# A change to a kernel

A Trainium2 kernel in Tile. Each change is traced through the code before it is run; then its result is given, and at the end why.

## The inputs

From the reference program:

~~~python
D_MODEL = 2048
BATCH = 1
SEQ = 256
DEPTH = 2
N_MEM = 256
NUM_MIXERS = 2
N_A = (DEPTH + 1) // 2
N_B = DEPTH // 2
MIX_WIDTH = (3 * D_MODEL) // 4
XA_HEADS = 4
XA_WIDTH = D_MODEL - MIX_WIDTH
XA_DIM = XA_WIDTH // XA_HEADS
HGRN_HEAD_DIM = 128
HGRN_HEADS = MIX_WIDTH // HGRN_HEAD_DIM
GLA_HEADS = 4
GLA_KEY_WIDTH = MIX_WIDTH // 2
GLA_DK = GLA_KEY_WIDTH // GLA_HEADS
GLA_DV = MIX_WIDTH // GLA_HEADS
GLA_GATE_RANK = 16
GLA_GATE_NORMALIZER = 16.0
CHUNK = 64
D_FF = ((8 * D_MODEL // 3 + 255) // 256) * 256
EPS = 1e-6
HGRN_IN = 4 * MIX_WIDTH + XA_WIDTH
GLA_IN = 2 * GLA_KEY_WIDTH + 2 * MIX_WIDTH + GLA_GATE_RANK + XA_WIDTH
kernel_name = "hgrn2_gla_interleaved_memxattn_trunk"
_drawn_inputs = setup_inputs
def setup_inputs(seed: int = 0) -> dict:
    key = jax.random.key(seed)
    ks = jax.random.split(key, 20)
    f32 = jnp.float32
    def nrm(k, shape, scale):
        return jax.random.normal(k, shape, f32) * scale
    def gain(k, shape):
        return 1.0 + 0.02 * jax.random.normal(k, shape, f32)
    return {
        "x": jax.random.normal(ks[0], (BATCH, SEQ, D_MODEL), f32),
        "mem": jax.random.normal(ks[1], (BATCH, N_MEM, D_MODEL), f32),
        "norm_mix": gain(ks[2], (DEPTH, D_MODEL)),
        "norm_ffn": gain(ks[3], (DEPTH, D_MODEL)),
        "norm_mem": gain(ks[4], (D_MODEL,)),
        "norm_final": gain(ks[5], (D_MODEL,)),
        "hgrn_w_in": nrm(ks[6], (N_A, D_MODEL, HGRN_IN), D_MODEL ** -0.5),
        "hgrn_lb_logits": nrm(ks[7], (N_A, MIX_WIDTH), 0.5),
        "hgrn_onorm": gain(ks[8], (N_A, HGRN_HEAD_DIM)),
        "gla_w_in": nrm(ks[9], (N_B, D_MODEL, GLA_IN), D_MODEL ** -0.5),
        "gla_w_gk": nrm(ks[10], (N_B, GLA_GATE_RANK, GLA_KEY_WIDTH), GLA_GATE_RANK ** -0.5),
        "gla_b_gk": nrm(ks[11], (N_B, GLA_KEY_WIDTH), 0.01),
        "gla_onorm": gain(ks[12], (N_B, GLA_DV)),
        "w_mem_kv": nrm(ks[13], (DEPTH, D_MODEL, 2 * XA_WIDTH), D_MODEL ** -0.5),
        "w_out": nrm(ks[14], (DEPTH, D_MODEL, D_MODEL), D_MODEL ** -0.5),
        "w_gate_up": nrm(ks[15], (DEPTH, D_MODEL, 2 * D_FF), D_MODEL ** -0.5),
        "w_down": nrm(ks[16], (DEPTH, D_FF, D_MODEL), D_FF ** -0.5),
    }
def setup_inputs(seed=0):
    import zlib
    import numpy as np
    out = dict(_drawn_inputs(seed))
    spreads = {}
    factors = {'norm_ffn': 2.727,
     'norm_mem': 8.0,
     'norm_final': 7.528,
     'hgrn_onorm': 4.132,
     'gla_b_gk': 25.355,
     'gla_onorm': 40.937}
    for name, (base, spread) in spreads.items():
        noise = np.random.default_rng([zlib.crc32(name.encode()), seed]).standard_normal(out[name].shape)
        drawn = base * np.exp(spread * noise) if base else spread * noise
        out[name] = __import__('jax').numpy.asarray(drawn.astype(out[name].dtype))
    for name, factor in factors.items():
        out[name] = (out[name] * factor).astype(out[name].dtype)
    return out
~~~

## The kernel

This version passes the check below. Parts that the changes do not touch are left out, as marked.

~~~python
from contextlib import ExitStack
import numpy as np
import concourse.bass as bass
import concourse.tile as tile
from concourse import mybir
from concourse._compat import with_exitstack
F32 = mybir.dt.float32
F32R = mybir.dt.float32r
BF16 = mybir.dt.bfloat16
U8 = mybir.dt.uint8
AF = mybir.ActivationFunctionType
ALU = mybir.AluOpType
AX = mybir.AxisListType
P = 128
T = 256
NT = T // P
D = 2048
KT = D // P
NQ = KT // 4
MIX = 1536
XA = 512
XH = 4
DFF = 5632
GR = 16
DK = 192
DV = 384
# ... lines 27 to 31 left out
def trunk_kernel(ctx: ExitStack, tc: tile.TileContext, x, mem, norm_mix, norm_ffn, norm_mem,
# ... lines 33 to 35 left out
    const = ctx.enter_context(tc.tile_pool(name="const", bufs=1))
    wts = ctx.enter_context(tc.tile_pool(name="wts", bufs=1))
    away = ctx.enter_context(tc.tile_pool(name="away", bufs=1, space=bass.MemoryType.DRAM))
    opp = ctx.enter_context(tc.tile_pool(name="opp", bufs=8))
    work = ctx.enter_context(tc.tile_pool(name="work", bufs=1))
    small = ctx.enter_context(tc.tile_pool(name="small", bufs=4))
    psum = ctx.enter_context(tc.tile_pool(name="psum", bufs=8, space=bass.MemoryType.PSUM))
# ... lines 43 to 49 left out
    for q, tg in enumerate(("F", "K", "Q", "sc")):
        mtok.append(work.tile([P, NT, 512], F32, tag=tg, name=f"mtok{q}"))
# ... lines 52 to 54 left out
    mrow = work.tile([P, P], F32, tag="T", name="mrow")
    nc.gpsimd.memset(mrow, 0.0)
    nc.sync.dma_start(out=mrow[0:KT, :], in_=norm_mem.rearrange("(k p) -> k p", p=P))
    prow = work.tile([P, P], F32, tag="scx", name="prow")
# ... lines 59 to 84 left out
    def load_params():
# ... lines 86 to 97 left out
        maskf = work.tile([P, NT, len(LEVELS) + 1, 64], F32, tag="Q", name="maskf")
# ... lines 99 to 130 left out
    pe, ve, ac = Engine(nc.tensor), Engine(nc.vector), Engine(nc.scalar)
    def here():
        return [(e, e.last) for e in (ve, ac)]
# ... lines 134 to 137 left out
    waiting = []
    def due(key, work):
        waiting.append((key, len(waiting), work))
        waiting.sort(key=lambda w: w[0])
# ... lines 142 to 150 left out
    def square_sum(src, acc, name):
        junk = work.tile([P, 512], BF16, tag="junk", name=f"junk_{name}")
        ac.activation(out=junk[:, 0:src.shape[1]], in_=src, func=AF.Square, accum_out=acc)
    class Quad:
# ... lines 155 to 159 left out
        def put(self, k, n, ps, gain=None):
            ho = self.h[:, k:k + n, :].rearrange("p k t -> p (k t)")
            lo = self.l[:, k:k + n, :].rearrange("p k t -> p (k t)")
            if gain is None:
                ac.activation(out=ho, in_=ps, func=AF.Copy)
                ve.tensor_tensor(out=lo, in0=ps, in1=ho.bitcast(F32), op=ALU.subtract)
            else:
                ac.activation(out=ho, in_=ps, func=AF.Copy, scale=gain)
# ... lines 168 to 177 left out
    def turns(ps, srcs, by=None):
# ... lines 179 to 181 left out
    def make_quad(quad, src, gains, same=False, parts=range(2), back=False):
# ... lines 183 to 191 left out
    def later(*pieces):
        pending.extend(pieces)
# ... lines 194 to 203 left out
    def side(shape, name):
        return wts.tile(shape, F32, tag="parts", name=name, bufs=6)
    def new_raw():
        i = n_w[0]
        n_w[0] += 1
        return i, wts.tile([P, 4, 512], F32, tag="raw", name=f"raw{i}", bufs=3)
    def split(src, name, by=2, turned=False, between=None):
        if isinstance(src, list):
            both = wts.tile([P, 2, 2, 512], F32R, tag="parts", name=f"parts{name}", bufs=6)
            for k in (1, 0):
                hi = both[:, 0, k:k + 1, :]
                ac.activation(out=hi, in_=src[k], func=AF.Copy, scale=-1.0)
# ... lines 216 to 221 left out
        if n == 1:
            both = wts.tile([P, 2, 1, 512], F32R, tag="part", name=f"parts{name}", bufs=2)
        else:
            both = wts.tile([P, 2, 2, 512], F32R, tag="parts", name=f"parts{name}", bufs=6)
        for k in range(0, n, by):
            j = min(k + by, n)
            if turned:
                hi = both[:, 0, k:j, 0:m]
                ac.activation(out=hi, in_=src[:, k:j, :], func=AF.Copy, scale=-1.0)
# ... lines 231 to 233 left out
            ac.copy(out=both[:, 0, k:j, 0:m], in_=src[:, k:j, :])
            low = (nc.gpsimd if free_port else ve).tensor_tensor(
                out=both[:, 1, k:j, 0:m], in0=src[:, k:j, :], in1=both[:, 0, k:j, 0:m].bitcast(F32), op=ALU.subtract)
            if free_port:
                tc.add_manual_dep(low.ins, free_port.pop(0), mybir.DependencyInfo(
# ... lines 239 to 241 left out
        i, raw = new_raw()
# ... lines 243 to 247 left out
    def project(quads, order, w, c0, n, name, parts=None, prep=None, by_tile=None, onto=None, key=None):
        parts = parts or [(0, n)]
        ps = [[mm_ps(f"{name}_{i}_{t}") for t in range(NT)] for i in range(len(parts))]
        if by_tile is None:
            groups = [([qi], range(NT)) for qi in range(len(order))]
        else:
            groups = [(range(len(order)), [t]) for t in range(NT)]
        got = {}
        for qis, ts in groups:
            for qi in qis:
                q = order[qi]
                if prep:
                    prep(q)
                if qi not in got:
                    got[qi] = weights(w, 4 * q, 4, c0, n)
                    if key is not None:
                        mark(key + qi)
                if onto and qi == 0:
                    for t in ts:
                        ac.copy(out=ps[0][t], in_=onto(t))
                for k, (hi, lo) in enumerate(got[qi]):
                    if key is None and (k == 2 or (k == 0 and qi > 0)):
                        step()
                    first = qi == 0 and k == 0 and not onto
                    last = qi == len(order) - 1 and k == 3
                    for t in ts:
                        xh, xl = quads[q].x(k, t)
                        for i, (o, m) in enumerate(parts):
                            acc = ps[i][t][:, 0:m]
                            free = dict(skip_group_check=True) if onto else {}
                            pe.matmul(acc, xh, hi[:, o:o + m], start=first, stop=False, **free)
                            pe.matmul(acc, xh, lo[:, o:o + m], start=False, stop=False, **free)
                            pe.matmul(acc, xl, hi[:, o:o + m], start=False, stop=last, **free)
            if by_tile is not None:
                by_tile(ts[0], ps[0][ts[0]])
        return ps if len(parts) > 1 else ps[0]
    PAIRS = "SSSSSOSB"
    HOMES = (("hq", "hq"),) * 4 + (("F", "K"), ("T", "sc"), ("Q", None), ("v", "gate"))
    FACTORS = {"S": ("x10", "x00", "x01", "x11", "s", "d0", "u", "z"), "O": ("x10", "x00", "x01", "x11", "d0", "d1"),
               "B": ("x10", "x00", "x01", "x11", "s", "d0", "u", "z", "d1")}
    class Forms:
        def __init__(self, p, name):
# ... lines 290 to 293 left out
            if tl is None:
                both = work.tile([P, 2, n, P], F32R, tag=th, name=f"{name}hl")
                self.h, self.l = both[:, 0], both[:, 1]
            else:
                pool = opp if th == "hq" else work
# ... lines 299 to 304 left out
        def put(self, ps, gains):
            g = work.tile([P, 8, P], F32, tag="stg", name=f"{self.name}g", bufs=2)
            for k in range(2):
                ac.activation(out=g[:, 2 * k:2 * k + 2, :], in_=ps[:, 2 * k * P:(2 * k + 2) * P].rearrange(
                    "p (a t) -> p a t", t=P), func=AF.Copy, scale=gains[k])
            tt = ve.tensor_tensor
            def parts(i, j, n):
                ac.copy(out=self.h[:, i:i + n, :], in_=g[:, j:j + n, :])
# ... lines 313 to 328 left out
    def load_apart(w, p, c1):
        both = work.tile([P, 1, 512], F32, tag="scx", name=f"T{n_w[0]}_{p}")
# ... lines 331 to 334 left out
    def load_pair(raw, w, p, c0, c1, n, kind, fed):
# ... lines 336 to 341 left out
        if kind == "S" and fed:
            rows = column(w, p, c1, n)
            if fed is True:
# ... lines 345 to 347 left out
        if kind == "S" and fed:
# ... lines 349 to 351 left out
    def seven(i, raw, fed, between=None, b00=None, ahead=None):
        n = raw.shape[2]
        tt = ve.tensor_tensor
        apart = fed if fed and fed is not True else None
# ... lines 356 to 362 left out
        if not fed:
            tt(out=raw[:, 1, :], in0=raw[:, 1, :], in1=raw[:, 2, :], op=ALU.add)
        if fed and begun:
# ... lines 366 to 369 left out
        if not (fed and begun):
# ... lines 371 to 386 left out
    class Pair:
        MORE = ("s", "d0", "u", "z")
        def __init__(self, name, more):
            self.main = opp.tile([P, 2, 4, P], F32R, tag="hq", name=f"{name}x")
# ... lines 391 to 399 left out
        def put(self, ps, gains):
            v = ps.rearrange("p (a t) -> p a t", t=P)
            if self.more is None:
                for k in range(2):
                    a = slice(2 * k, 2 * k + 2)
                    ac.activation(out=self.main[:, 0, a, :], in_=v[:, a, :], func=AF.Copy, scale=gains[k])
# ... lines 406 to 408 left out
            g = work.tile([P, 8, P], F32, tag="stg", name=f"{self.name}g", bufs=2)
            for k in range(2):
                a = slice(2 * k, 2 * k + 2)
                ac.activation(out=g[:, a, :], in_=v[:, a, :], func=AF.Copy, scale=gains[k])
            further(g)
            for part, j in ((self.main, 0), (self.more, 4)):
                ac.copy(out=part[:, 0], in_=g[:, j:j + 4, :])
                ve.tensor_tensor(out=part[:, 1], in0=g[:, j:j + 4, :], in1=part[:, 0].bitcast(F32), op=ALU.subtract)
    class Pairs:
        def __init__(self, a, b):
            self.pairs = a, b
        def x(self, k, t):
            return self.pairs[k // 2].x(k % 2, t)
    class More:
        def __init__(self, quad, j, tag, name):
            self.x = lambda k, t: quad.x(2 * j + k, t)
            a = slice(2 * j, 2 * j + 2)
            g = work.tile([P, 8, P], F32, tag="stg", name=f"{name}g", bufs=2)
# ... lines 427 to 429 left out
            self.more = (opp if tag == "hq" else work).tile([P, 2, 4, P], F32R, tag=tag, name=f"{name}m")
            ac.copy(out=self.more[:, 0], in_=g[:, 4:8, :])
# ... lines 432 to 440 left out
    def project_two(pairs, plan, w, c0, c1, n, name, give, view=lambda ps: ps, onto=None, prep=None, behind=None,
                    base=0, fed=True):
# ... lines 443 to 461 left out
        def early():
            l, r = give()
            out.extend((l(0), l(1), r(0), r(1)))
            s0, s1, e1, e0 = out
            ac.copy(out=s0, in_=view(ps[1][:, 0:n]))
# ... lines 467 to 475 left out
        def come(at):
            i, raw = new_raw()
            if i == 0:
                load_pair(raw, w, order[at], c0, c1, n, plan[at], fed)
            if prep:
                prep(at)
            if i > 0:
                load_pair(raw, w, order[at], c0, c1, n, plan[at], fed)
            return i, raw
        def ahead(at):
            i, raw = come(at)
            came.append((i, raw, split(raw[:, 0:1, 0:n], f"{i}a")[0]))
        for at, (p, kind) in enumerate(zip(order, plan)):
            i, raw, b00 = came.pop() if came else (*come(at), None)
            if kind == "S":
                more = (lambda: ahead(at + 1)) if plan[at + 1:at + 2] == "S" else None
                args = seven, i, raw[:, :, 0:n], fed, None, b00, more
                todo = held(behind, *args) if behind else args[0](*args[1:])
                last = at == plan.rindex("S")
                for b in (1, 6, 7, 5, 2, 4, 3) if last else (3, 2, 1, 6, 7, 5, 4):
                    product(b, pairs[p].get(todo[b][0]), todo[b][1])
# ... lines 497 to 505 left out
            for k, (lf, rt) in enumerate(((b00, b01), (b10, b11))):
                step()
                for b, t, right_factor in ((2, 0, lf), (4, 1, lf), (8, 1, rt), (3, 0, rt)):
                    if b == 8 and len(pending) > MANY:
                        step()
                    product(b, pairs[p].x(k, t), right_factor)
        for to, b in zip(out, (2, 4, 3, 8)):
            add(to, b, to)
    def project_halves(forms, kinds, order, w, c0, c1, name, key, keep, apart):
# ... lines 515 to 533 left out
        def ahead(at):
            if at < len(order) and kinds[order[at]] == "S":
                i, raw = come(at)
                came.append((i, raw, split(raw[:, 0:1, :], f"{i}a")))
        for at, p in enumerate(order):
# ... lines 539 to 547 left out
            else:
# ... lines 549 to 552 left out
                if kind == "O":
                    todo.append([(2, "x01", b10), (5, "x11", b11), (4, "x11", b10), (3, "d1", b11)])
                else:
# ... lines 556 to 558 left out
                    todo.append([(2, "x01", b10), (3, "x01", b11), (7, "x11", b11), (4, "x11", e1)])
# ... lines 560 to 566 left out
    def h_quad(hq, q, gain, ss, name, queue=later, sevens=SEVEN):
        for t in range(NT):
            square_sum(h[:, t, q * 512:(q + 1) * 512], ss[:, t, q:q + 1], f"{name}{q}{t}")
        def turn():
            both = []
            for p in (2 * q, 2 * q + 1):
                both.append(Pair(f"{name}{p}", p < sevens))
                ps = transposes([lambda t, c=(2 * p + k) * P: h[:, t, c:c + P] for k in range(2)], f"tp_{name}{p}", True)
                both[-1].put(ps, [gain[:, 2 * p + k:2 * p + k + 1] for k in range(2)])
            hq[q] = Pairs(*both)
            hq.setdefault("pairs", {}).update({2 * q: both[0], 2 * q + 1: both[1]})
# ... lines 578 to 596 left out
    def new_ss(name):
        return small.tile([P, NT, NQ], F32, tag="hss", name=name)
# ... lines 599 to 603 left out
    def more_of(quads, p, tag, name, behind=None):
        pairs = quads["pairs"]
        pairs[p] = held(behind, More, quads[p // 2], p % 2, tag, name) if behind else More(quads[p // 2], p % 2, tag, name)
    def quad_pairs(quads):
        quads["pairs"] = {p: Half(quads, p) for p in range(len(PAIRS))}
    memq = {}
    quad_pairs(memq)
    def prep_mem(at):
        if at == 2:
            begun.extend(here())
# ... lines 614 to 616 left out
        if q not in seen:
# ... lines 618 to 628 left out
            for p in (2 * q, 2 * q + 1):
                if f"{p}S" in MEM[0]:
                    later(None, lambda p=p: more_of(memq, p, "hq", f"mem{p}"))
# ... lines 632 to 634 left out
    def mem_scale():
        mss = small.tile([P, NT, 4], F32, tag="mss", name="mss", bufs=1)
        for q in range(NQ):
            for t in range(NT):
                if q == 0:
                    ac.hold = dict(begun)[ac]
                square_sum(mtok[q][:, t, :], mss[:, t, q:q + 1], f"m{q}{t}")
        mred = small.tile([P, NT], F32, tag="mred", name="mred", bufs=1)
# ... lines 643 to 645 left out
    for l in range(2):
        kv = side([P, 2, XH * T], f"kv{l}")
        kT.append(kv[:, 0, :].rearrange("p (h t) -> p h t", t=T))
        vm.append(kv[:, 1, :].rearrange("p (m c) -> p m c", c=XA))
        ks = work.tile([P, NT, XA], F32, tag="stg", name=f"ks{l}", bufs=2)
        project_two(memq["pairs"], MEM[l], w_mem_kv[l], 0, XA, XA, f"m{l}",
                    lambda: [lambda t: ks[:, t, :], lambda t: vm[l][:, t, :]], prep=prep_mem if l == 0 else None)
        if l == 0:
            later(*[lambda p=p: more_of(memq, p, "hq", f"mem{p}") for p in range(len(PAIRS))
# ... lines 655 to 657 left out
            hq, ss, first_turns = {}, new_ss("ss_x"), []
            for q in range(NQ):
                h_quad(hq, q, g_mix[0], ss, "hx", later if q > 1 else first_turns.append)
        for d in (ks, vm[l]):
            for t in range(NT):
                ac.activation(out=d[:, t, :], in_=d[:, t, :], func=AF.Copy, scale=rm[:, t:t + 1])
# ... lines 664 to 670 left out
    def attention(l, ps, r, yq):
        xs = work.tile([P, NT, XA], F32, tag="stg", name=f"xs{l}", bufs=2)
        for t in range(NT):
            for c0, src in ps[t]:
                ac.activation(out=xs[:, t, c0:c0 + src.shape[1]], in_=src, func=AF.Copy, scale=r[:, t:t + 1])
        scale = float(P) ** -0.5
        st = {}
        def turn_queries():
            st["xT"] = xT = work.tile([P, XH, T], F32, tag="Q", name=f"xT{l}")
# ... lines 680 to 682 left out
        def softmax(t):
            xT = st["xT"]
            prob = st["prob", t] = work.tile([P, XH, T], F32, tag="FK"[t], name=f"prob{l}{t}")
            mx, nb, sm, rs = [small.tile([P, XH], F32, tag=tg, bufs=2, name=f"{tg}{l}{t}") for tg in ("mx", "nb", "sm", "rs")]
            for j in range(2):
# ... lines 688 to 693 left out
                ve.tensor_scalar(out=nb[:, 2 * j:2 * j + 2], in0=mx[:, 2 * j:2 * j + 2],
                                        scalar1=-scale, scalar2=None, op0=ALU.mult)
                for i in range(2):
                    c = 2 * j + i
                    ac.activation(out=prob[:, c, :], in_=sp[:, i * T:(i + 1) * T], func=AF.Exp,
                                         scale=scale, bias=nb[:, c:c + 1], accum_out=sm[:, c:c + 1])
# ... lines 700 to 703 left out
        def turn_probs(m):
            pT = st["pT", m] = work.tile([P, XH, T], F32, tag=("T", "sc")[m], name=f"pT{l}{m}")
# ... lines 706 to 709 left out
        def mix():
            quad = yq[3] = Quad("tq", f"y{l}_3")
# ... lines 712 to 721 left out
    def decays(st, F, name):
        n = F.shape[2]
        tots = work.tile([P, n * T], F32, tag="T", name=f"T{name}")
        st["T"] = {1: F.rearrange("p t n c -> p (t n c)")}
        at = 0
# ... lines 727 to 732 left out
    def put_queries(st, Q, banks, scale):
        n, ns = 2, Q.shape[3]
        tq, tp, c = ns * P, n * P, (2, n * P // 2)
        for j, ps in enumerate(banks):
            ac.activation(out=at(Q, j * n * P, (tq + 1, NT), c), in_=at(ps, 0, (tp + 1, NT), c), func=AF.Copy, scale=scale)
        for j, ps in enumerate(banks):
            ve.scalar_tensor_tensor(out=at(Q, j * n * P + 1, (tq - 1, NT), c), in0=at(ps, 1, (tp - 1, NT), c), scalar=scale,
                                    in1=at(st["T"][2], j * n * P // 2, (tq // 2, NT), (1, n * P // 2)),
                                    op0=ALU.mult, op1=ALU.mult)
        for j, ps in enumerate(banks):
            ac.activation(out=at(Q, (ns * NT + j * n) * P + 2, (tq - 2, NT), (4, n * P // 4), (1, 2)),
                          in_=at(ps, 1, (tp - 1, NT), (4, n * P // 4), (2, 2)), func=AF.Copy, scale=scale)
    def pack(st, m, home):
        n = st["K"].shape[2]
        nb = n * P // (2 * m)
        ac.copy(out=at(home, 0, (m, NT), (2 * m, nb), (1, m)), in_=at(st["K"], 0, (n * P + m, NT), (2 * m, nb), (1, m)))
        st["keys"] = home
    def first_keys(st, name):
        pack(st, 1, work.tile([P, st["K"].shape[2], P], F32, tag="scx", name=f"k1{name}"))
    def gated_scores(st, heads, name):
# ... lines 753 to 779 left out
        def even_diagonal():
            sc = st["sc"] = work.tile([P, ng, P], F32, tag="sc", name=f"sc{name}")
# ... lines 782 to 786 left out
        def pairs():
# ... lines 788 to 805 left out
        def across():
            scx = st["scx"] = work.tile([P, nh, P], F32, tag="scx", name=f"scx{name}")
# ... lines 808 to 811 left out
            ac.copy(out=scx.rearrange("p a t -> p (a t)"), in_=px[:, 0:nh * P])
        return [even_diagonal, None, pairs, None, lambda: level(2), lambda: level(3), None, lambda: level(4),
# ... lines 814 to 821 left out
    def hgrn_group(w, g, hq, r, yq):
        st = {}
        def stages(plan, *what):
            dst = []
            def give():
                for c0, name, func in what:
                    tag, bufs = ("stg", 2) if name in "fq" else (name, 1)
                    dst.append(work.tile([P, NT, 512], F32, tag=tag, name=f"{name}s{g}", bufs=bufs))
                return [lambda t, d=d: d[:, t, :] for d in dst]
            (ca, na, fa), (cb, nb, fb) = what
            project_two(hq["pairs"], plan, w, ca + 512 * g, cb + 512 * g, 512, f"h{na}{g}", give)
            for d, (c0, name, func) in zip(dst, what):
                for t in range(NT):
                    ac.activation(out=d[:, t, :], in_=d[:, t, :], func=func, scale=r[:, t:t + 1])
            return dst
        def turn_f():
            F = work.tile([P, NT, 4, P], F32, tag="F", name=f"F{g}")
            K = st["K"] = work.tile([P, NT, 4, P], F32, tag="K", name=f"K{g}")
# ... lines 840 to 849 left out
        def turn_q():
            Q = st["Q"] = work.tile([P, 2, NT, 4, P], F32, tag="Q", name=f"Q{g}")
            put_queries(st, Q, [by_tiles([lambda t, c=2 * j + i: qs[:, t, c * P:(c + 1) * P] for i in range(2)], f"tq{g}{j}")
                                for j in range(2)], 1.0)
        def read():
            for t in range(NT):
# ... lines 856 to 862 left out
                for a in range(4):
                    c = slice(a * P, (a + 1) * P)
                    ve.scalar_tensor_tensor(out=gate[:, t, c], in0=po[:, c], scalar=ro[:, a:a + 1],
                                                   in1=gate[:, t, c], op0=ALU.mult, op1=ALU.mult)
        def turn_y():
            yq[g] = make_quad(Quad("tq", f"y0_{g}"), lambda k, t: gate[:, t, k * P:(k + 1) * P], lambda k: g_ho, same=True, back=True)
        fs, qs = stages("----SSS-", (MIX, "f", AF.Sigmoid), (0, "q", AF.Silu))
        later(None, None, turn_f, turn_q, None, None, *gated_scores(st, [[0], [1], [2], [3]], f"h{g}"))
        v, gate = stages("----SSS-" if g < 2 else "----SS--", (2 * MIX, "v", AF.Copy), (3 * MIX, "gate", AF.Silu))
        later(*([None, None, read, None, turn_y] if g < 2 else [read, None, turn_y]))
    def hgrn(hq, scale, yq):
        w = hgrn_w_in[0]
        later(*first_turns)
        got = []
        ps = project(hq, (2, 3, 0, 1), w, 4 * MIX, XA, "hx", prep=lambda q: q == 1 and got.append(scale()))
        r, = got
        attention(0, [[(0, ps[t])] for t in range(NT)], r, yq)
        for g in range(3):
            hgrn_group(w, g, hq, r, yq)
    def gla_pair(w, pr, dec, decay, hq, r, yq):
        kw = MIX // 2
        st = {}
        def turn_k():
            decays(st, dec[pr], f"g{pr}")
            K = st["K"] = work.tile([P, NT, 4, P], F32, tag="K", name=f"GK{pr}")
            for j in range(2):
                tp = by_tiles([lambda t, i=i: ks[:, t, j, i * P:(i + 1) * P] for i in range(2)], f"tgk{pr}{j}")
                ac.copy(out=K[:, :, 2 * j:2 * j + 2, :].rearrange("p t h c -> p t (h c)"), in_=tp.rearrange("p (t c) -> p t c", t=NT))
            first_keys(st, f"g{pr}")
        def turn_q():
            Q = st["Q"] = work.tile([P, 2, NT, 4, P], F32, tag="Q", name=f"GQ{pr}")
            put_queries(st, Q, [by_tiles([lambda t, i=i: qs[:, t, j, i * P:(i + 1) * P] for i in range(2)], f"tgq{pr}{j}")
                                for j in range(2)], float(DK) ** -0.5)
        def read(a):
            hd = 2 * pr + a
            for t in range(NT):
                po = aux_ps(f"gpo{hd}{t}")
                readout(st, a, 2, t, lambda s: v[a][:, s, :], po[:, 0:DV])
                ss = small.tile([P, 4], F32, tag="oss", name=f"goss{hd}{t}")
                square_sum(po[:, 0:DV], ss[:, 0:1], f"go{hd}{t}")
                ro = rstd(ss[:, 0:1], 1, DV, f"gro{hd}{t}")
                ve.scalar_tensor_tensor(out=gate[a][:, t, :], in0=po[:, 0:DV], scalar=ro[:, 0:1],
                                               in1=gate[a][:, t, :], op0=ALU.mult, op1=ALU.mult)
        def turn_y(a):
            hd = 2 * pr + a
            for i in range(3):
                f = 3 * hd + i
                q, k = divmod(f, 4)
                if k == 0:
                    yq[q] = Quad("tq", f"y1_{q}")
                tp = transposes([lambda t: gate[a][:, t, i * P:(i + 1) * P]], f"ty1_{f}", True)
                yq[q].put(k, 1, tp[:, 0:T], g_go[:, i:i + 1])
        dst = []
        def give():
            for name in "kq":
                dst.append(work.tile([P, NT, 2, T], F32, tag="stg", name=f"gs{name}{pr}", bufs=2))
                nc.gpsimd.memset(dst[-1][:, :, :, DK:T], 0.0)
            return [lambda t, d=d: d[:, t, :, 0:DK] for d in dst]
        project_two(hq["pairs"], "-----SS-", w, kw + pr * 2 * DK, pr * 2 * DK, 2 * DK, f"gk{pr}", give,
                    lambda ps: ps.rearrange("p (a c) -> p a c", c=DK), fed=False)
        for d in dst:
            for t in range(NT):
                ac.activation(out=d[:, t, :, 0:DK], in_=d[:, t, :, 0:DK], func=AF.Copy, scale=r[:, t:t + 1])
        ks, qs = dst
        scores = gated_scores(st, [[0, 1], [2, 3]], f"g{pr}")
        if pr == 0:
            scores[5:5] = [lambda: decay(1), None]
        later(None, None, turn_k, turn_q, None, None, *scores)
        GLA = (("-----SS-", "-----SS-"), ("-----SS-", "-----SS-"))
        gate, v = [], []
        for a in range(2):
            def give():
                for dst, tag in ((gate, "gate"), (v, "v")):
                    dst.append(work.tile([P, NT, DV], F32, tag=tag, name=f"g{tag}{pr}{a}"))
                return [lambda t, d=d[a]: d[:, t, :] for d in (gate, v)]
            project_two(hq["pairs"], GLA[pr][a], w, 2 * kw + MIX + (2 * pr + a) * DV, 2 * kw + (2 * pr + a) * DV, DV,
                        f"gg{pr}{a}", give, fed=False)
            for dst, func in ((gate[a], AF.Silu), (v[a], AF.Copy)):
                for t in range(NT):
                    ac.activation(out=dst[:, t, :], in_=dst[:, t, :], func=func, scale=r[:, t:t + 1])
            later(None, None, lambda a=a: read(a), None, lambda a=a: turn_y(a))
    def gla(hq, scale, yq):
        w = gla_w_in[0]
        half = (GR + XA) // 2
        kv = side([P, 2, XH * T], "kv")
        nc.scalar.dma_start(out=kv, in_=kv_out)
        kT[1] = kv[:, 0, :].rearrange("p (h t) -> p h t", t=T)
        vm[1] = kv[:, 1, :].rearrange("p (m c) -> p m c", c=XA)
        gk = side([P, 6, T], "gk")
        wgk = gk[:, 0:4, :]
# ... lines 953 to 965 stand in the diff
            tp = transposes([lambda t: low[:, t, :]], "tlow")
            ve.tensor_copy(lowT, tp[:, 0:T])
        def decay(pr):
            F = dec[pr] = work.tile([P, NT, 4, P], F32, tag="F", name=f"GF{pr}")
            ab = work.tile([P, NT, 4, P], F32, tag="stg", name=f"ab{pr}", bufs=2)
            for a in range(2):
                hd = 2 * pr + a
                zp = aux_ps(f"zp{hd}")
                for j in range(2):
                    pe.matmul(zp[:, j * T:(j + 1) * T], wgk[:, hd, j * P:(j + 1) * P], lowT,
                                     start=True, stop=True)
                for j in range(2):
                    zs = zp[:, j * T:(j + 1) * T].rearrange("p (t c) -> p t c", c=P)
                    bz = b_gk[j][:, hd:hd + 1]
                    ac.activation(out=ab[:, :, 2 * a + j, :], in_=zs, func=AF.Abs, bias=bz)
                    ve.tensor_scalar(out=F[:, :, 2 * a + j, :], in0=zs, scalar1=bz, scalar2=0.0,
                                            op0=ALU.add, op1=ALU.min)
            abf = ab.rearrange("p t n c -> p (t n c)")
            Ff = F.rearrange("p t n c -> p (t n c)")
            ac.activation(out=abf, in_=abf, func=AF.Exp, scale=-1.0)
# ... lines 986 to 992 stand in the diff
    PARTS = ((0,), (1, 2), (3, 4), (5, 6), (7, 8), (9, 10))
    KINDS = ("SHHSHOSO", "HHSSSOSO", "SSHSSOSO", "SSSSSOSS", "SSSSSOSS")
    ORDERS = ((0, 1, 2, 3, 4, 5, 6, 7), (0, 1, 2, 5, 3, 4, 6, 7))
    WHEN = (dict(sums=101, gate=101, turn=((102, 103), (104, 105)), back=(13, 101)),
            dict(sums=10, gate=12, turn=((12, 100), (12, 100)), back=(100, 101)),
            dict(sums=10, gate=12, turn=((12, 101), (12, 101)), back=(100, 101)),
            dict(sums=10, gate=11, turn=((13, 101), (13, 101)), back=(13, 101)))
    def ffn(l, forms, r, after, tail=None):
        sq = {}
        ready = {}
        def first(b):
            if KINDS[min(b, 4)][0] != "S":
                return {}
            return ready.pop(b, None) or {0: load_apart(w_gate_up[l], 0, DFF + 512 * b)}
        def up_block(b):
            ps = project_halves(forms, KINDS[min(b, 4)], ORDERS[b > 0], w_gate_up[l], 512 * b, DFF + 512 * b, f"f{l}_{b}_",
                                100 * b, 0 if b else 3, first(b))
            when = WHEN[min(b, 3)]
            got = {}
            def sums():
                got["e"] = e = work.tile([P, NT, 512], F32, tag="stg", name=f"e{l}_{b}", bufs=2)
                got["s"] = s = work.tile([P, NT, 512], F32, tag="stg", name=f"s{l}_{b}", bufs=2)
                e0, e1, s0, s1 = e[:, 0, :], e[:, 1, :], s[:, 0, :], s[:, 1, :]
                ac.copy(out=e0, in_=ps[1])
                for out, p, q in ((e1, 6, e0), (s0, 2, e0), (s1, 7, e1), (e0, 5, s1), (e1, 5, e1),
                                  (s1, 4, s1), (e1, 3, e1)):
                    ve.tensor_tensor(out=out, in0=ps[p], in1=q, op=ALU.add)
                    if (p == 6 or out is e0) and b:
                        free_port.append(ve.last)
            def gate():
                e, s = got["e"], got["s"]
                for t in range(NT):
                    ac.activation(out=s[:, t, :], in_=s[:, t, :], func=AF.Silu, scale=r[:, t:t + 1])
                for t in range(NT):
                    ve.scalar_tensor_tensor(out=s[:, t, :], in0=e[:, 1 - t, :], scalar=r[:, t:t + 1], in1=s[:, t, :],
                                            op0=ALU.mult, op1=ALU.mult)
            def turn(j):
                if j == 0:
                    sq[b] = Quad("tq", f"s{l}_{b}")
                got[j] = transposes([lambda t, c=(2 * j + i) * P: got["s"][:, t, c:c + P] for i in range(2)],
                                    f"tp_{sq[b].h.name}{j}")
            due(100 * b + when["sums"], sums)
            due(100 * b + when["gate"], gate)
            for j, (k0, k1) in enumerate(when["turn"]):
                due(100 * b + k0, lambda j=j: turn(j))
                due(100 * b + k1, lambda j=j: sq[b].put(2 * j, 2, got[j]))
        def down(i, n, key, back):
            if i == len(PARTS) - 1:
                if n == NQ - 1 and tail:
                    flush()
                    project(sq, PARTS[i], w_down[l], 512 * n, 512, f"fd{l}_{i}_{n}", by_tile=tail,
                            onto=lambda t: h[:, t, D - 512:D])
                    return
                ps = project(sq, PARTS[i], w_down[l], 512 * n, 512, f"fd{l}_{i}_{n}")
                add_h(ps, 512 * n, 512)
                after(n)
                return
            hs = h[:, :, 512 * n:512 * n + 512]
            ps = project(sq, PARTS[i], w_down[l], 512 * n, 512, f"fd{l}_{i}_{n}", onto=lambda t: hs[:, t, :], key=key)
            def give_back():
                for t in range(NT):
                    ac.copy(out=hs[:, t, :], in_=ps[t])
            due(back, give_back)
        todo = []
        for b in range(DFF // 512):
            up_block(b)
            if b + 1 < DFF // 512:
                ready[b + 1] = first(b + 1)
            todo += [(i, n) for i, part in enumerate(PARTS) if part[-1] == b - 1 for n in range(NQ)]
            for j in range(2):
                if todo:
                    down(*todo.pop(0), 100 * b + 10 + 2 * j, 100 * b + WHEN[min(b, 3)]["back"][j])
        mark(100 * (DFF // 512 + 1))
        Engine.kept = False
        last = PARTS[-1]
        sq["pairs"] = {p: Half(sq, p) for p in range(2 * last[0], 2 * last[-1] + 2)}
        n = 0
        made = []
        for plan in ENDS[l]:
            for p, tag in ((2 * last[0] + int(c), "FKT"[int(c)] if c < "3" else "sc") for c in plan[::2] if c + "S" in plan):
                if p not in made:
                    made.append(p)
                    more_of(sq, p, tag, f"s{l}_{p}")
            parts = []
            def give():
                parts.extend(work.tile([P, NT, 512], F32, tag="stg", name=f"fd{l}_{n + i}s", bufs=2) for i in range(2))
                return [lambda t, d=d: d[:, t, :] for d in parts]
            project_two(sq["pairs"], plan, w_down[l], 512 * n, 512 * n + 512, 512, f"fd{l}_{n}", give, base=2 * last[0],
# ... lines 1081 to 1084 left out
        for n in range(n, NQ):
# ... lines 1086 to 1089 left out
    scale = lambda ss=ss: h_scale(ss, "rx", True)
    for l in range(2):
        yq = {}
        (hgrn if l == 0 else gla)(hq, scale, yq)
        hq2, ss2 = {}, new_ss(f"ss_f{l}")
        quad_pairs(yq)
        mores = [lambda p=p, tag=tag: more_of(yq, p, tag, f"y{l}_{p}", turned[0])
# ... lines 1097 to 1101 left out
        def one(n, order):
            ps = project(yq, order, w_out[l], 512 * n, 512, f"wo{l}_{n}", prep=lambda q: n == 0 and q == 2 and y_done())
# ... lines 1104 to 1107 left out
        parts = []
        def give():
            parts.extend(work.tile([P, NT, 512], F32, tag="stg", name=f"wo{l}_{n}s", bufs=2) for n in range(2))
            return [lambda t, d=d: d[:, t, :] for d in parts]
        project_two(yq["pairs"], OUT, w_out[l], 512, 1024, 512, f"wo{l}", give,
# ... lines 1113 to 1115 left out
        one(3, range(NQ))
# ... lines 1117 to 1119 left out
        if l == 0:
            hq = {}
            ffn(0, hq2, r2, lambda n: h_quad(hq, n, g_mix[1], ss, "hm1_", sevens=2))
            scale = lambda ss=ss: h_scale(ss, "rm1", True)
        else:
            gf = []
            def close(n, t):
                hs = h[:, t, n * 512:(n + 1) * 512]
                square_sum(hs, ss[:, t, n:n + 1], f"fin{n}{t}")
                if n < NQ - 1:
                    ve.tensor_tensor(out=hs, in0=hs, in1=gf[-1][:, n % 2 * 512:(n % 2 + 1) * 512], op=ALU.mult)
            def last(n):
                if n % 2 == 0:
                    gf.append(work.tile([P, 1024], F32, tag="stg", name=f"gf{n}", bufs=2))
# ... lines 1134 to 1137 left out
            def tail(t, ps):
                red = small.tile([P, NT], F32, tag="hred", name=f"fin_red{t}")
                ve.reduce_sum(out=red[:, 0:1], in_=ss[:, t, 0:NQ - 1], axis=AX.X)
                ve.tensor_scalar(out=red[:, 1:2], in0=red[:, 0:1], scalar1=1.0 / D, scalar2=EPS, op0=ALU.mult, op1=ALU.add)
                square_sum(ps, ss[:, t, NQ - 1:NQ], f"fin{NQ - 1}{t}")
                v = small.tile([P, 8], F32, tag="rv", name=f"rfin{t}_v")
                r = small.tile([P, 8], F32, tag="rr", name=f"rfin{t}_r")
                ve.tensor_scalar(out=v[:, 0:1], in0=ss[:, t, NQ - 1:NQ], scalar1=1.0 / D, scalar2=red[:, 1:2],
                                 op0=ALU.mult, op1=ALU.add)
                nc.gpsimd.tensor_tensor(out=r[:, 0:1], in0=v[:, 0:1], in1=mhalf[:, 0:1], op=ALU.pow)
                for c0, c1 in ((0, 512), (1024, 1536), (512, 1024), (1536, D)):
                    hs = h[:, t, c0:c1]
                    if c0 == 1024:
                        ac.activation(out=hs, in_=hs, func=AF.Copy, scale=r[:, 0:1])
# ... lines 1152 to 1172 left out
def kernel(**inputs):
# ... lines 1174 to 1178 left out
    for name, a in {**given, **_constants()}.items():
        arrays[f"in_{name}_dram"] = a
        args.append(nc.dram_tensor(f"in_{name}_dram", a.shape, mybir.dt.from_np(a.dtype), kind="ExternalInput").ap())
    for i, (shape, dtype) in enumerate(_OUTS):
        dt = mybir.dt.from_np(np.dtype(dtype))
        args.append(nc.dram_tensor(f"out_{i}_dram", shape, dt, kind="ExternalOutput").ap())
# ... lines 1185 to 1188 left out
~~~

## The check

Each version is built for the chip and then run in the instruction-level simulator with its race detector on. The run must end, and the outputs must be finite and agree with the reference within bounds. A version can fail by a data race, a semaphore race, a deadlock, NaN or inf, wrong values, a read of memory that it has not written, or a refusal by the build. The simulator fills memory that was never written with NaN and refuses most reads of bytes that still belong to an earlier tile. Tile gives a tile its slot at its first write; tiles of one tag take their slots in the order in which the code first writes them, while other ready work may be reordered; a deadlock over slots is found when the kernel is built. The race detector takes semaphore waits and drains, with what follows from them, as order. Queue order serves between TensorE's matmuls and transposes, except in the row-tile case below; on another engine it does not order a compute instruction's write after an earlier compute instruction's read, whatever the distance. It also counts as data races, when nothing orders them, two engines on one PSUM bank and 32-partition quadrant, reads included; two matmuls from different row tiles of one tiling mode into one bank and quadrant; and two Pool instructions in which different Q7 cores both read or both write the same 16 partitions, the cores being counted from each operand's start partition. A wait on an engine's compute instruction covers its earlier compute instructions. Most reads of SBUF or PSUM bytes last written under another tensor's name are refused, padding included.

## Change 1, to the kernel above

~~~diff
--- before.py
+++ after.py
@@ -953,13 +953,17 @@
         nc.gpsimd.memset(wgk, 0.0)
         nc.sync.dma_start(out=wgk[0:GR, :, 0:DK], in_=gla_w_gk[0].rearrange("r (h c) -> r h c", c=DK))
         got = []
-        psx = [project(hq, range(NQ), w, 3 * MIX + i * half, half, f"gx{i}",
-                       prep=lambda q: len(got) == 0 and q == 3 and got.append(scale())) for i in range(2)]
+        psx = []
+        def give():
+            psx.extend(work.tile([P, NT, half], F32, tag=tag, name=f"gx{tag}") for tag in ("gate", "v"))
+            return [lambda t, d=d: d[:, t, :] for d in psx]
+        project_two(hq["pairs"], "-----SS-", w, 3 * MIX, 3 * MIX + half, half, "gx", give,
+                    prep=lambda at: at == 4 and got.append(scale()), fed=False)
         r, = got
         low = gk[:, 4, :].rearrange("p (t c) -> p t c", c=P)
         nc.gpsimd.memset(low, 0.0)
         for t in range(NT):
-            ac.activation(out=low[:, t, 0:GR], in_=psx[0][t][:, 0:GR], func=AF.Copy, scale=r[:, t:t + 1])
+            ac.activation(out=low[:, t, 0:GR], in_=psx[0][:, t, 0:GR], func=AF.Copy, scale=r[:, t:t + 1])
         lowT = gk[:, 5, :]
         dec = {}
         def turn_low():
@@ -986,7 +990,7 @@
             ac.activation(out=abf, in_=abf, func=AF.Ln, bias=1.0)
             ve.tensor_tensor(out=Ff, in0=Ff, in1=abf, op=ALU.subtract)
             ac.activation(out=Ff, in_=Ff, func=AF.Exp, scale=1.0 / 16.0)
-        attention(1, [[(0, psx[0][t][:, GR:half]), (half - GR, psx[1][t][:, 0:half])] for t in range(NT)], r, yq)
+        attention(1, [[(0, psx[0][:, t, GR:half]), (half - GR, psx[1][:, t, :])] for t in range(NT)], r, yq)
         later(turn_low, lambda: decay(0))
         for pr in range(2):
             gla_pair(w, pr, dec, decay, hq, r, yq)
~~~

### Trace

1. Hunks.
 - Hunk 1a: two `project` calls, whose results sat in PSUM, become one `project_two` with plan "-----SS-", columns 3*MIX and 3*MIX+half, n=half, `fed=False`. Results go to `work` tiles of tags "gate" and "v", bufs=1, shape [P, NT, half].
 - Hunk 1b: `prep` now fires `scale()` at position 4; `low` reads `psx[0][:, t, 0:GR]`.
 - Hunk 2: `attention` takes SBUF slices instead of PSUM ones.

2. Columns and shapes. half=(16+512)//2=264. 3*MIX=4608, the second block starts at 4872 and ends at 5136. GLA_IN=1536+3072+16+512=5136, so the last column is inside. The gate and v slots hold at least NT*512 fp32 from hgrn (`tag, bufs = ... (name, 1)`), 4096 bytes per partition; the new tiles need 2*264*4=2112. No growth.

3. Are all result bytes written? `early` takes `l(0), l(1), r(0), r(1)` as s0, s1, e1, e0, and `for to, b in zip(out, (2, 4, 3, 8)): add(to, b, to)` finishes all four. Each is a full [P, 264] slice with the identity view, from product banks cut to `0:n`. Left is c0 and right is c1, matching `psx[0]` and `psx[1]`. The existing gate/v call has the same give shape with n=384. The middle adds sit in lines 467 to 475, left out.

4. Does the product form suit n=264? `come` loads with n, `seven` gets `raw[:, :, 0:n]`, and its width is `raw.shape[2]`; `split` writes `0:m`. Nothing printed demands 384 or 512. One fp32 output row is 1056 bytes, below the 2 KiB bank the Trainium skill gives as the limit for one matmul.

5. Are the left factors there? `hq["pairs"]` is evaluated at the call. It is filled by `turn` from `h_quad`, queued by `later` as each `after(n)` runs. The dict is made by the first turn and then updated in place, so later pairs show up in the passed object. Block 0's turn is queued two projections before ffn(0) ends. For block 3, the old projection offered six steps before reading quad 3 (one at qi=0, two each at qi=1 and 2, one at qi=3). The new loop runs `step()` twice per "-" position, so ten over positions 0 to 4. The default `order` is in lines 443 to 461, left out; which pair sits at position 0 is unseen.

6. Do the S pairs have their extra factors? `sevens=2` gives `more` to pairs 0 and 1. The same plan string on the same `hq["pairs"]` is used by `gla_pair`, and nothing printed changes those pairs between the calls, so plan and factors agree provided the turns have been emitted.

7. Does `scale` run once and in time? `come(at)` calls `prep` in either branch, and `came.pop()` prevents a second call for one position. Position 4 is "-", so one append occurs and `r, = got` unpacks. Its sums of squares are emitted directly in `h_quad`, outside `turn`, so all four columns of `ss` precede it. The products use h with only its gain applied; r is applied afterwards in `low` and `xs`, as before.

8. Slots of "gate" and "v". Previous owner: pair 7 of the ffn forms, `("v", "gate")` in HOMES, last read by the final up block, which precedes the down projections. Next owner: the `give` of `gla_pair`. Readers of the new tiles are the `low` activations and the `xs` loop of `attention`, both emitted immediately rather than through `later`. So every reader is traced before the next first write, and Tile can release the slot. No cycle shows.

9. Side tiles: `kv` and `gk` hold two of six "parts" slots. They are still live during `gla_pair(0)`: `decay` reads `wgk` from queued pieces. That call's product loop therefore already runs with four slots.

10. PSUM: the old form kept two accumulators for each call until `low` and `attention` read them. The new form uses the eight-product set and evacuates to SBUF. Pending turns also want banks; the hgrn and gla calls likewise step queued transposes inside `project_two`. The allocation in the unseen lines cannot be totalled.

11. Attention ranges: part one covers xs columns 0 to 248 (`GR:half` is 248 wide), part two 248 to 512. `src.shape[1]` is 248 and 264, filling 512. ScalarE may read SBUF, and Tile tracks tile dependencies. Values: the recombination adds rounding of the kind already used for keys, gates and memory projections.

12. Weighing: no fault is reached on the printed lines. The riskiest access is the early read of pairs from `hq["pairs"]` while turns are queued, closed in part by the in-place `update` and by `step()` before each product group; the unseen order leaves some doubt. For the tile reuse, the immediate `xs` loop closes it. The forecast is a pass.

Verdict before the run: it passes the check (chance of passing: 79 in 100).

### Result

The version passed the check. It also gave the right result on a Trainium2 chip.

## Why change 1 passed

A near version deadlocked:

~~~text
DeadlockException: Deadlock detected!
Tile xs1_10296 (needed by I-10297, InstActivation from kernel.py::122) is waiting for a slot of tag 'stg' of pool 'work' (bufs=2); all of that tag's slots are held by gx0s_10258, gx1s_10259.
Tile parts226a_10435 (needed by I-10436, InstTensorCopy from kernel.py::122) is waiting for a slot of tag 'parts' of pool 'wts' (bufs=6); all of that tag's slots are held by gk_9966, kv_9964, parts224a_10304, parts224b_10307, parts225a_10354, parts225b_10357.
Tile raw229_10597 (needed by I-10598, InstDMACopy from kernel.py::347) is waiting for a slot of tag 'raw' of pool 'wts' (bufs=3); all of that tag's slots are held by raw226_10432, raw227_10478, raw228_10540.
[cut]
~~~

From that version to this one:

~~~diff
--- before.py
+++ after.py
@@ -956,5 +956,5 @@
         psx = []
         def give():
-            psx.extend(work.tile([P, NT, half], F32, tag="stg", name=f"gx{i}s", bufs=2) for i in range(2))
+            psx.extend(work.tile([P, NT, half], F32, tag=tag, name=f"gx{tag}") for tag in ("gate", "v"))
             return [lambda t, d=d: d[:, t, :] for d in psx]
         project_two(hq["pairs"], "-----SS-", w, 3 * MIX, 3 * MIX + half, half, "gx", give,
~~~

The likeliest place to break was the slot for `xs`. `attention` creates it with `tag="stg"`, `bufs=2`, and the `ac.activation(out=xs[...], in_=src, ...)` loop fills it from both projection results. Each result must stay live until that loop has read it.

In the near version the results also used `tag="stg"`, `bufs=2`. The message shows the cycle: `xs1_10296` waits for a slot of 'stg', and both are held by `gx0s_10258` and `gx1s_10259`. Neither can be released until writes into `xs1` have read it, and `xs1` gets its slot only at its first write. The 'parts' and 'raw' waits are likely later work backing up behind this; the message is cut.

The passing line is `tag=tag, name=f"gx{tag}") for tag in ("gate", "v")`. The results then occupy neither 'stg' slot, so they do not block `xs`. The 'gate' and 'v' tiles are next wanted by `give` in `gla_pair`, traced after `attention` has emitted the `xs` loop; nothing the loop needs waits on that later owner.

The deciding rule comes from the check's statement (a tile takes its slot at first write) and the message: a tile must not need a slot whose every holder is released only by that tile's own writes. The near version deadlocked at build, so it gives no program for a chip. This version ran correctly on one.

The trace in hindsight. Step 8 decided it: the readers of the new tiles are emitted at once, before `gla_pair` writes 'gate' and 'v' again. It never says that `xs` takes 'stg', so the cycle the new tags avoid went unnamed, and step 12 ranks the early read of `hq["pairs"]` as riskiest instead.

Step 5 leaves out, at "ten over positions 0 to 4", that `if b == 8 and len(pending) > MANY` can add one `step()` per k, so ten is the least and twenty the most from the printed loop alone.

Step 8 is false in "which precedes the down projections": `ffn` calls `down` inside the loop over up blocks, so eighteen of the 24 down projections are traced before the final up block and six after it. Its conclusion stands, since the final up block is still traced before `gla` starts.

Steps 3, 5 and 10 rested partly on left-out lines: the middle adds, the default `order` and the bank allocation. The pass settles those doubts for this version. Step 9's two held slots agree with the message, which lists `gk_9966` and `kv_9964`.

To carry over. When a matmul result moves from PSUM into a pool tile, compare its tag and bufs with the tile its consumer first writes: if the results fill every slot of that tag and are released only by that consumer, the build deadlocks.
